# A change to a kernel

A Trainium2 kernel in raw Bass. Each change is traced through the code before it is run; then its result is given, and at the end why.

## The inputs

From the reference program:

~~~python
D_MODEL = 1024
BATCH = 1
SEQ = 256
DEPTH = 2
DEC_BATCH = 8
DEC_SEQ = 4
PAST_LEN = 1024
PAGE_SIZE = 128
N_AB = (DEPTH + 1) // 2
N_C = DEPTH // 2
MLA_HEADS = 8
Q_LORA = 384
KV_LORA = 256
NOPE_DIM = 64
ROPE_DIM = 32
QK_DIM = NOPE_DIM + ROPE_DIM
V_DIM = 64
ROPE_THETA = 10000.0
Q_BLOCK = 128
GLA_HEADS = 4
GLA_DK = 128
GLA_DV = 128
GLA_GATE_RANK = 16
GLA_TAU = 16.0
GLA_CHUNK = 64
S5_GROUP = 16
S5_GROUPS = D_MODEL // S5_GROUP
S5_STATE = 64
DT_MIN = 0.001
DT_MAX = 0.1
D_FF = 4 * D_MODEL
PLE_DIM = 256
EPS = 1e-6
IN_SPLITS = (Q_LORA, KV_LORA, ROPE_DIM, GLA_HEADS * GLA_DK, GLA_HEADS * GLA_DK,
             GLA_HEADS * GLA_DV, GLA_GATE_RANK, GLA_HEADS * GLA_DV)
IN_AB = sum(IN_SPLITS)
MIX_AB = MLA_HEADS * V_DIM + GLA_HEADS * GLA_DV
kernel_name = 'mla_gla_s5_hybrid_step'
~~~

The reference program's inputs, by name, type and shape:

~~~text
x_prompt: float32 [1, 256, 1024]
x_sample: float32 [8, 4, 1024]
cache_ckv: float32 [1, 80, 128, 256]
cache_kpe: float32 [1, 80, 128, 32]
state_gla: float32 [1, 8, 4, 128, 128]
state_s5_re: float32 [1, 8, 64, 64]
state_s5_im: float32 [1, 8, 64, 64]
page_table: int32 [8, 8]
p_prompt: float32 [2, 1, 256, 256]
p_sample: float32 [2, 8, 4, 256]
g_norm_ab: float32 [1, 1024]
w_in_ab: float32 [1, 1024, 2736]
g_qlat: float32 [1, 384]
w_uq: float32 [1, 384, 768]
g_kvlat: float32 [1, 256]
w_ukv: float32 [1, 256, 1024]
g_qh: float32 [1, 96]
g_kh: float32 [1, 96]
w_gla_a2: float32 [1, 16, 512]
b_gla_a: float32 [1, 512]
g_gla_o: float32 [1, 128]
w_out_ab: float32 [1, 1024, 1024]
g_norm_c: float32 [1, 1024]
s5_a_re: float32 [1, 64, 64]
s5_a_im: float32 [1, 64, 64]
s5_log_dt: float32 [1, 64]
s5_b_re: float32 [1, 64, 64, 16]
s5_b_im: float32 [1, 64, 64, 16]
s5_c_re: float32 [1, 64, 16, 64]
s5_c_im: float32 [1, 64, 16, 64]
s5_d: float32 [1, 1024]
w_glu: float32 [1, 1024, 2048]
g_norm_mlp: float32 [2, 1024]
w_up: float32 [2, 1024, 4096]
w_down: float32 [2, 4096, 1024]
g_norm_ple: float32 [2, 1024]
w_ple_gate: float32 [2, 1024, 1024]
w_ple_proj: float32 [2, 256, 1024]
~~~

## The kernel

This version passes the check below. Parts that the changes do not touch are left out, as marked.

~~~python
from contextlib import ExitStack
import numpy as np
import concourse.bass as bass
from concourse import mybir
F32 = mybir.dt.float32
F32R = mybir.dt.float32r
I32 = mybir.dt.int32
ALU = mybir.AluOpType
ACT = mybir.ActivationFunctionType
AX = mybir.AxisListType
P = 128
D, DB = 1024, 8
TP, NS, TS = 256, 8, 4
TN = NS * TS
T = TP + TN
H, NOPE, ROPE, VD = 8, 64, 32, 64
QK = NOPE + ROPE
QB, KB = 3, 2
PAGE, NPG, POOL = 128, 8, 80
NG = NS * NPG // 4
NP = NS * NPG // 2
SLOTS = 34
GH, GD, GC = 4, 128, 64
NCH = TP // GC
FB = 32
SB = 32
J = TP // TS + NS
# ... lines 28 to 30 left out
RING = 5
UNIT = 2048
NEG = -1e30
UNITS = (["cq01", "cq2kv0", "kv1x"] + ["gq0", "gq1", "gk0", "gk1", "gv0", "gv1", "gr0", "gr1"]
         + [f"out{i}" for i in range(4)]
         + [f"up0_{i}" for i in range(16)] + [f"down0_{i}" for i in range(16)] + ["proj0"] + [f"gate0_{i}" for i in range(4)]
# ... lines 37 to 44 stand in the diff
        out[name] = (at, n)
        at += n
    return out, at
# ... lines 48 to 50 left out
PARAM, NPARAM = lay([("g_ab", 8), ("g_mlp0", 8), ("g_ple0", 8), ("g_c", 8), ("g_mlp1", 8), ("g_ple1", 8),
                     ("g_qlat", 3), ("g_kvlat", 2), ("g_qh", 1), ("g_kh", 1), ("g_kpe", 1), ("g_o", 1),
                     ("s5_d", 32), ("a_re", 32), ("a_im", 32), ("log_dt", 32)])
AB, NAB = lay([("wuq", QB * H * QK), ("wuk", KB * 512), ("wuv", KB * 512), ("cqn", QB * T), ("ckvn", KB * T),
# ... lines 55 to 57 left out
S5A, NS5 = lay([("Bre", SB * 128), ("Bim", SB * 128), ("Cre", SB * 5 * 32), ("Cim", SB * 5 * 32), ("toep", SB * 128),
                ("a2", FB * T), ("coef", 20 * 32)])
NARENA = max(NAB, NS5)
class Groups:
    def __init__(self):
        self.of = {}
        self.order = {"main": 0, "side": 0}
        self.freed = [0] * 8
    def add(self, name, kind, readers=1):
        n = self.order[kind]
        bank = n % 4 + (4 if kind == "side" else 0)
        self.of[name] = (kind, bank, n + 1, self.freed[bank], readers)
# ... lines 70 to 87 left out
        for tt in range(3):
# ... lines 89 to 104 left out
    for tt in range(2):
# ... lines 106 to 123 left out
    for tt in range(3):
# ... lines 125 to 158 left out
    for L in range(2):
# ... lines 160 to 185 left out
def program(nc, ins, outs):
    g = plan()
    ctx = ExitStack()
    with ctx:
        sb = lambda name, n, dt=F32: ctx.enter_context(nc.sbuf_tensor(name, [P, n], dt))
# ... lines 191 to 202 stand in the diff
        hT = sb("hT", DB * T)
        sq = sb("sq", 4 * T)
        rs = sb("rs", T)
# ... lines 206 to 213 left out
        def view(buf, offset, size, **shape):
            v = buf[:, offset:offset + size]
            if shape:
                keys = list(shape)
                v = v.rearrange("p (" + " ".join(keys) + ") -> p " + " ".join(keys), **{k: shape[k] for k in keys})
            return v
# ... lines 220 to 222 left out
        prm = lambda name, **s: view(par, *PARAM[name], **s)
        bc = lambda ap, shape: ap.broadcast_to(shape)
        h3 = view(hT, 0, DB * T, b=DB, t=T)
        n3 = view(nT, 0, DB * T, b=DB, t=T)
# ... lines 227 to 237 left out
        kh = ab("kh", h=H, t=T)
        gq = ab("gq", h=GH, t=T)
        gk = ab("gk", h=GH, t=T)
        gr = ab("gr", h=GH, t=T)
        gv = ab("gv", t=3, n=512)
        S = ab("S", k=NPG, b=NS, c=32)
        ksq = ab("ksq", s=2, h=H, n=NOPE)
# ... lines 245 to 249 left out
        kpe = ab("kpe", g=NG, k=PAGE)
        qbd = ab("qbd", b=NS, k=4, c=8)
        ga = ab("ga")
        kpen = ab("kpen")
# ... lines 254 to 256 left out
        lin = ab("lin")
        stat = ab("stat")
        kto, pgo, So = AB["temp"][0], AB["pages"][0], AB["S"][0]
# ... lines 260 to 266 stand in the diff
        at = kto
        def gtemp(size, **s):
            nonlocal at
            v = view(arena, at, size, **s)
# ... lines 271 to 277 left out
        kt = gtemp(GH * T, h=GH, t=T)
        qb = gq
        kd = gtemp(GH * T, h=GH, t=T)
# ... lines 281 to 287 stand in the diff
        s0 = [view(arena, AB["kh"][0], 1024, b=NS, v=GD), view(arena, AB["kh"][0] + 1024, 1024, b=NS, v=GD)]
        vmask = view(arena, AB["temp"][0] + 3 * 512 + 2 * GH * T, 1024, b=NS, v=GD)
        ebl = view(arena, AB["wuq"][0], GH * T, h=GH, t=T)
        ogt = view(arena, AB["wuq"][0] + GH * T, GH * T, h=GH, t=T)
# ... lines 292 to 298 left out
        Bre, Bim = s5("Bre", s=SB, i=4, c=32), s5("Bim", s=SB, i=4, c=32)
# ... lines 300 to 306 left out
        t16 = [view(arena, to0 + 3072 + 512 * i, 512, s=SB, c=16) for i in range(2)]
        a2hi = view(split["a2hi"], 0, FB * T, f=FB, t=T)
        a2lo = view(split["a2lo"], 0, FB * T, f=FB, t=T)
# ... lines 310 to 316 stand in the diff
        ustk = view(arena, a20, SB * J, s=SB, j=J)
        to = a20 + SB * J
        rcos, rsin, mag = (view(arena, to + SB * JP * i, SB * JP, s=SB, j=JP) for i in range(3))
        rt = [view(arena, to + SB * JP * 2 + 1024 * i, 1024) for i in range(2)]
# ... lines 321 to 334 left out
        def sems(names):
            return [sem(n) for n in names.split()]
# ... lines 337 to 348 stand in the diff
            "hi_ready unit_split n_hi n_split a_hi a_split p_hi p_split gate_ready pool_step rotation_ready turned_back toep_d x_ready")
        unit_in = [sem(f"unit_in{i}") for i in range(RING)]
# ... lines 351 to 361 left out
        def result(eng, name):
            kind, bank, n = g.of[name][:3]
            eng.wait_ge(main_ready if kind == "main" else side_ready, n)
            return PS[bank]
        def bank_of(name):
            return evacuated[g.of[name][1]]
        def copied(eng, name, n=None):
            _, bank, _, before, readers = g.of[name]
            eng.wait_ge(evacuated[bank], before + (readers if n is None else n))
        def unit_done(u):
            n = UNITS[u]
            last = {"cq01": "cq1", "cq2kv0": "ckv0", "kv1x": "kpe"}.get(n)
            if last is None:
                if n[:2] in ("gq", "gk", "gr"):
                    last = (n[:2], 2 * int(n[2]) + 1)
                elif n[:2] == "gv":
                    last = ("gv", int(n[2]), 2)
                elif n[:3] == "out":
                    last = ("out", 2 * int(n[3:]) + 1)
                elif n[:2] == "up":
                    last = ("up", int(n[2]), 2 * int(n[4:]) + 1)
                elif n[:4] == "down":
                    last = ("down", int(n[4]), int(n[6:]) // 2)
                elif n[:4] == "proj":
                    last = ("proj", int(n[4]), 7)
                elif n[:4] == "gate":
                    last = ("gate", int(n[4]), 2 * int(n[6:]) + 1)
                else:
                    last = ("glu_g", int(n[3:]))
            return g.of[last][2]
# ... lines 392 to 399 left out
        def stack(eng, tokens, half, done):
            eng.wait_ge(n_ready, 28 + 4 * half)
            for i in tokens:
                for q in range(4):
                    to, frm = stacked(i, q, half)
                    eng.dma_start(to, frm).then_inc(done[half], 16)
        def unstack(eng, tokens, half):
            for i in range(4 * half, 4 * half + 4):
                copied(eng, ("y5", i))
            for i in tokens:
                for q in range(4):
                    frm, to = stacked(i, q, half)
                    eng.dma_start(to, frm).then_inc(unstack_in[half], 16)
        @block.sync
        def _(sp):
# ... lines 415 to 432 left out
            first = U["up0_0"] + 1
# ... lines 434 to 448 left out
        def _(pool):
# ... lines 450 to 506 left out
            def link(ins):
                step[0] += 1
                ins.then_inc(pool_step, 1)
                pool.wait_ge(pool_step, step[0])
# ... lines 511 to 565 left out
        def _(pe):
            def bank(name):
                _, b, _, before, _ = g.of[name]
                if before:
                    pe.wait_ge(evacuated[b], before)
                return PS[b]
            def ready(ins, name):
                ins.then_inc(main_ready if g.of[name][0] == "main" else side_ready, 1)
            def unit(name):
                u = U[name]
                pe.wait_ge(unit_in[u % RING], 16 * (u // RING + 1))
                return ring[u % RING]
            def sumsq(k):
                ps = bank(("ss", k))
                for b in range(DB):
                    pe.wait_ge(sq_ready, 8 * k + b + 1)
                    mm = pe.matmul(ps[:, 0:T], o1024, sq3[:, b % 4], start=b == 0, stop=b == DB - 1)
                    if b == DB - 1:
                        ready(mm, ("ss", k))
                    else:
# ... lines 586 to 593 stand in the diff
                for k in range(blocks):
                    if wait:
                        wait(k)
                    xh, xl = rhs(k)
                    pe.matmul(ps[:, 0:T], wh[:, k, col:col + P], xh, start=first and k == 0, stop=False)
                    pe.matmul(ps[:, 0:T], wh[:, k, col:col + P], xl, start=False, stop=False)
                    mm = pe.matmul(ps[:, 0:T], wl[:, k, col:col + P], xh, start=False, stop=last and k == blocks - 1)
# ... lines 601 to 606 stand in the diff
                ps = bank(name) if first else PS[g.of[name][1]]
                wv = w[:, off:off + blocks * width].rearrange("p (k n) -> p k n", n=width)
                for k in range(blocks):
                    if wait:
                        wait(k)
                    mm = pe.matmul(ps[base:base + m, 0:T], wv[:, k, col:col + m], rhs(k), start=first and k == 0, stop=last and k == blocks - 1)
                if last:
                    ready(mm, name)
            nk = lambda k: n3[:, k]
            def norm_wait(k):
# ... lines 617 to 631 stand in the diff
                    copied(pe, f"cq{i}" if first == 0 else f"ckv{i}")
                    mm = pe.matmul(ps[:, 0:T], o1, sqlat[:, first + i], start=i == 0, stop=i == n - 1)
# ... lines 634 to 649 stand in the diff
            pe.wait_ge(ckpe_squared, 1)
            for i in range(NG):
                mm = pe.matmul(ps[:, 4 * i:4 * i + 4], kpesq[:, i], cst("page4"), start=i == 0, stop=i == NG - 1, skip_group_check=True)
            ready(mm, "kpss")
            perm = cst("perm")
            pe.wait_ge(ckpe_scaled, 1)
            for c in range(4):
# ... lines 657 to 665 stand in the diff
                ps = bank(("q", h))
                for k in range(QB):
                    mm = pe.matmul(ps[0:QK, 0:T], wuq[:, k, QK * h:QK * h + QK], cqn[:, k], start=k == 0, stop=k == QB - 1)
                ready(mm, ("q", h))
            pe.wait_ge(ckvn_ready, 1)
# ... lines 671 to 682 left out
            pe.wait_ge(kpeg_ready, 1)
            ready(pe.matmul(ps[64:96, 0:T], perm[64:96, 64:96], kh[64:96, 0], start=True, stop=True), "krot")
            for h in range(H):
                ps = bank(("kss", h))
                copied(pe, ("k", h))
                pe.wait_ge(kpe_squared, 1)
# ... lines 689 to 716 left out
            def values(h):
# ... lines 718 to 722 left out
                lo = 64 * (h % 2)
# ... lines 724 to 795 left out
            for h in range(GH):
                copied(pe, ("ktok", h))
                for half in range(2):
                    ps = bank(("gs", h, half))
                    lo = 64 * half
# ... lines 801 to 804 left out
            for h in range(GH):
# ... lines 806 to 812 left out
                for b in range(NS):
                    lo = TP + TS * b
# ... lines 815 to 876 left out
            for h in range(H):
                lo, co = 64 * (h % 2), TN * (h // 2)
# ... lines 879 to 889 left out
            def mlp(L):
                sumsq(1 + 3 * L)
                if L == 1:
# ... lines 893 to 899 stand in the diff
                            project_split(("down", L, i), w, 0, P, lambda k: (a2hi[:, 16 * half + k], a2lo[:, 16 * half + k]),
                                          (lambda k: pe.wait_ge(a_split, 16 * half + k + 1)) if i == 0 else None,
                                          blocks=16, first=half == 0, last=half == 1)
                    return
                for u in range(16):
                    w = unit(f"up{L}_{u}")
                    for c in range(2):
                        project(("up", L, 2 * u + c), w, P * c, P, 256, nk, norm_wait(1 + 3 * L) if u == 0 and c == 0 else None)
# ... lines 908 to 933 left out
            def ple(L):
                sumsq(2 + 3 * L)
                if L == 1:
                    wp = split_unit(f"proj{L}")
                    pe.wait_ge(p_split, 1)
                    for i in range(8):
# ... lines 940 to 946 stand in the diff
                for i in range(8):
                    project(("proj", L, i), wp, P * i, P, D, lambda k: p3[:, k], blocks=2)
                    if i % 2 == 0:
                        w = unit(f"gate{L}_{i // 2}")
                    project(("gate", L, i), w, P * (i % 2), P, 256, nk, norm_wait(2 + 3 * L) if i == 0 else None)
# ... lines 952 to 981 left out
            for i in range(-3, 8):
                if i + 3 < 8:
                    inputs(2 * i + 6)
                    inputs(2 * i + 7)
                if i >= 0:
# ... lines 987 to 993 stand in the diff
        @block.scalar
        def _(act):
            step = [0]
            def link(ins):
                step[0] += 1
                ins.then_inc(act_step, 1)
                act.wait_ge(act_step, step[0])
# ... lines 1001 to 1003 left out
            def square(k, b):
# ... lines 1005 to 1012 left out
                    act.activation(sq3[:, b % 4], h3[:, b], ACT.Square).then_inc(sq_ready, 1)
            def rsqrt(out, name, rows=P, scale=1.0):
                ps = result(act, name)
                link(act.activation(out, ps[0:rows, 0:T], ACT.Ln, scale=scale, bias=eps[0:rows, :]))
# ... lines 1017 to 1027 stand in the diff
            act.activation(kpen[64:96, :], ps[0:32, 0:T], ACT.Copy).then_inc(bank_of("kpe"), 1)
            act.wait_ge(ga_one, 1)
            act.activation(ga[0:16, :], ps[32:48, 0:T], ACT.Copy).then_inc(bank_of("kpe"), 1)
            copied(act, "kpe")
            act.activation(sq96k[64:96], bc(kpen[64:96, :].unsqueeze(1), [32, H, T]), ACT.Square).then_inc(kpe_squared, 1)
# ... lines 1033 to 1045 stand in the diff
            for h in range(H):
                ps = result(act, ("k", h))
                act.activation(sq96k[0:NOPE, h], ps[0:NOPE, 0:T], ACT.Square).then_inc(bank_of(("k", h)), 1)
            for h in range(H):
                rsqrt(r96[0:QK, h], ("qss", h), QK)
            act.wait_ge(qh_ready, 1)
            for h in range(H):
                rsqrt(r96[0:QK, h], ("kss", h), QK)
            for tt in range(2):
                ps = result(act, ("v", tt))
                act.activation(vtok[:, tt], ps[:, :], ACT.Copy).then_inc(bank_of(("v", tt)), 1)
            ps = result(act, "ctok")
            act.activation(ctok[0:TN, 0:256], ps[0:TN, 0:256], ACT.Copy).then_inc(bank_of("ctok"), 1)
# ... lines 1059 to 1062 left out
            def squared_keys(lo, hi):
                for n in range(2 * lo, 2 * hi):
# ... lines 1065 to 1068 left out
                    act.activation(ksq[:, n % 2].rearrange("p h n -> p (h n)"), ps[:, :], ACT.Square).then_inc(bank_of(name), 1)
# ... lines 1070 to 1098 left out
            act.activation(qt, dT, ACT.Exp, scale=1 / 16).then_inc(decay_ready, 1)
            squared_keys(10, 13)
            for h in range(GH):
                ps = result(act, ("ktok", h))
                act.activation(ktok[:, h, 0:TP], ps[:, 0:TP], ACT.Copy).then_inc(bank_of(("ktok", h)), 1)
                act.activation(ktok[0:TN, h, TP:384], ps[0:TN, TP:384], ACT.Copy).then_inc(bank_of(("ktok", h)), 1)
            squared_keys(13, 14)
            act.wait_ge(decay_ready, 4)
            for h in range(GH):
                ps = result(act, ("go", h))
                act.activation(dT[:, h], ps[:, 0:T], ACT.Square).then_inc(bank_of(("go", h)), 1)
# ... lines 1110 to 1113 left out
            def key_factors(c):
# ... lines 1115 to 1117 left out
                act.activation(r, r, ACT.Exp, scale=-0.5).then_inc(kfactor_ready, 1)
            def weights(c):
                copied(act, f"mB{c}")
                act.activation(S[:, :, 4 * c:4 * c + 4], S[:, :, 4 * c:4 * c + 4], ACT.Exp, scale=SCALE).then_inc(p_all, 1)
                new = ab("snew")[0:TN, P * c:P * c + P]
                act.activation(new, new, ACT.Exp, scale=SCALE).then_inc(p_all, 1)
# ... lines 1124 to 1127 left out
            squared_keys(22, NP)
            key_factors(1)
            weights(1)
# ... lines 1131 to 1149 stand in the diff
                    if unit_of:
                        hi_unit(unit_of(i) + 2)
                    ps = result(act, names[i])
# ... lines 1153 to 1155 left out
                    act.activation(e, ps[:, 0:T], ACT.Exp, scale=-1.0).then_inc(bank_of(names[i]), 1)
                    copied(act, names[i])
                    link(act.activation(e, e, ACT.Ln, bias=1.0))
                    act.activation(e, e, ACT.Exp, scale=-1.0).then_inc(gate_ready, 1)
# ... lines 1160 to 1164 left out
            act.activation(cf(0), prm("log_dt"), ACT.Exp).then_inc(s5_exp, 1)
# ... lines 1166 to 1168 left out
            act.activation(cf(4), cf(1), ACT.Exp).then_inc(s5_sin, 1)
            act.activation(cf(5), cf(2), ACT.Sin).then_inc(s5_sin, 1)
            act.activation(cf(6), cf(2), ACT.Sin, scale=0.5).then_inc(s5_sin, 1)
            table_with_exp_and_ln()
            act.wait_ge(s5_zero, 1)
            for e in range(4):
# ... lines 1175 to 1178 left out
                for r, dst in enumerate((Bre, Bim)):
                    for half in range(2):
                        lo = 64 * half
                        act.activation(dst[lo:lo + 64, :, 3 - e, 16 * half:16 * half + 16], src[r][lo:lo + 64], ACT.Copy).then_inc(b_copied, 1)
            for e in range(5):
# ... lines 1184 to 1187 left out
                for r, dst in enumerate((Cre, Cim)):
                    for half in range(2):
                        lo = 64 * half
                        act.activation(dst[lo:lo + 64, :, e, 16 * half:16 * half + 16], src[r][lo:lo + 64], ACT.Copy,
                                       scale=1.0 if r == 0 else -1.0).then_inc(c_copied, 1)
# ... lines 1193 to 1244 left out
            act.activation(phi, p3, ACT.Copy).then_inc(p_hi, 1)
# ... lines 1246 to 1252 left out
            n_hi_parts(lambda b: act.wait_ge(n_ready, 40 + b + 1))
            gates(16, [("gate", 1, i) for i in range(8)], lambda i: U[f"gate1_{i // 2}"])
        @block.vector
        def _(dve):
            step = [0]
            V = nc.vector
            def link(ins):
                step[0] += 1
                ins.then_inc(dve_step, 1)
                dve.wait_ge(dve_step, step[0])
            def norm(k, gain):
                copied(dve, ("ss", k))
                for b in range(DB):
                    if k == 3:
                        o, x, r = n3[:, b].rearrange("p (i j) -> p j i", i=TS), h3[:, b].rearrange("p (j i) -> p j i", i=TS), rs[:, :].rearrange("p (j i) -> p j i", i=TS)
                    else:
                        o, x, r = n3[:, b], h3[:, b], rs[:, :]
                    V.scalar_tensor_tensor(o, x, gain[:, b:b + 1], r, ALU.mult, ALU.mult).then_inc(n_ready, 1)
# ... lines 1271 to 1296 stand in the diff
            V.tensor_scalar(ab("kpe"), ab("kpe"), prm("g_kpe"), None, ALU.mult).then_inc(ckpe_scaled, 1)
            dve.wait_ge(ckpe_scaled, 1)
            kpc = ab("kpe", c=4, b=2, n=256)
            for c in range(4):
# ... lines 1301 to 1303 left out
                V.tensor_tensor(krt[:, c % 2], ps[:, :].rearrange("p (b n) -> p b n", b=2), bc(cst("sinC").unsqueeze(1), [P, 2, 256]), ALU.mult).then_inc(bank_of(("krotc", c)), 1)
                link(V.tensor_tensor(kpc[:, c], kpc[:, c], bc(cst("cosC").unsqueeze(1), [P, 2, 256]), ALU.mult))
                copied(dve, ("krotc", c))
# ... lines 1307 to 1315 stand in the diff
                copied(dve, ("q", h), 1)
                V.tensor_scalar(qh[0:QK, h], ps[0:QK, 0:T], prm("g_qh")[0:QK], None, ALU.mult).then_inc(bank_of(("q", h)), 1)
            copied(dve, "kpe")
            V.tensor_scalar(kh[64:96, 0], kpen[64:96, :], prm("g_kh")[64:96], None, ALU.mult).then_inc(kpeg_ready, 1)
            for h in range(H):
                ps = result(dve, ("k", h))
                copied(dve, ("k", h), 1)
                V.tensor_scalar(kh[0:NOPE, h], ps[0:NOPE, 0:T], prm("g_kh")[0:NOPE], None, ALU.mult).then_inc(bank_of(("k", h)), 1)
# ... lines 1324 to 1333 left out
            V.tensor_tensor(qh[0:QK], qh[0:QK], r96[0:QK], ALU.mult).then_inc(qh_ready, 1)
            ps = result(dve, "krot")
            V.tensor_tensor(tA[64:96], ps[64:96, 0:T], sinN, ALU.mult).then_inc(bank_of("krot"), 1)
            dve.wait_ge(kpeg_ready, 1)
# ... lines 1338 to 1342 left out
            V.tensor_tensor(kh[0:NOPE], kh[0:NOPE], r96[0:NOPE], ALU.mult).then_inc(kh_ready, 1)
            V.tensor_tensor(kh[64:96], r96[64:96], bc(tB[64:96].unsqueeze(1), [32, H, T]), ALU.mult).then_inc(kh_ready, 1)
            dve.wait_ge(qbd_zero, 2)
            for par2 in range(2):
                lo = 64 * par2
# ... lines 1348 to 1400 left out
            for c in range(NCH):
                lo = GC * c
                V.tensor_tensor(dT[:, :, lo:lo + GC], bT[:, :, lo:lo + GC], bc(bT[:, :, lo + GC // 2 - 1:lo + GC // 2], [P, GH, GC]), ALU.subtract)
                V.tensor_tensor(kd[:, :, lo:lo + GC], bc(bT[:, :, lo + GC - 1:lo + GC], [P, GH, GC]), bT[:, :, lo:lo + GC], ALU.subtract)
            for b in range(NS):
                lo = TP + TS * b
# ... lines 1407 to 1420 left out
            for h in range(GH):
                for c in range(NCH):
                    name = ("gs", h, c % 2)
                    ps = result(dve, name)
                    add = ps[:, P * (c // 2):P * (c // 2) + P]
# ... lines 1426 to 1509 left out
            def add_to_h(names, at=0):
                for i, n in enumerate(names, at):
                    ps = result(dve, n)
                    V.tensor_tensor(h3[:, i], h3[:, i], ps[:, 0:T], ALU.add).then_inc(bank_of(n), 1)
            def up(L, which):
                for i in which:
# ... lines 1516 to 1532 stand in the diff
                    if b < DB:
                        V.scalar_tensor_tensor(n3[:, b], h3[:, b], gain[:, b:b + 1], rs[:, :], ALU.mult, ALU.mult).then_inc(n_ready, 1)
                    if b:
                        n_lo(use, b - 1)
            def up_split(i):
                if i < FB:
# ... lines 1539 to 1541 left out
                    V.tensor_tensor(a2[:, i], a2[:, i], ps[:, 0:T], ALU.mult).then_inc(bank_of(("up", 1, i)), 1)
                if i:
                    dve.wait_ge(a_hi, i)
                    V.tensor_tensor(a2lo[:, i - 1], a2[:, i - 1], as_whole(a2hi[:, i - 1]), ALU.subtract).then_inc(a_split, 1)
            def gated(base, values, gates, permuted=False, unit_of=None):
                for i in range(8):
# ... lines 1548 to 1557 left out
                    V.tensor_tensor(h, h, x, ALU.add).then_inc(h_gated, 1)
# ... lines 1559 to 1654 left out
            for i in range(8):
                z = zq[i % 2]
                for j in range(2):
# ... lines 1658 to 1663 left out
                    V.tensor_tensor(z[:, :, two], v, bc(rcos[:, blk].unsqueeze(1), [P, 2, 2, JP]), ALU.mult).then_inc(bank_of(name), 1)
# ... lines 1665 to 1682 left out
            for o in range(2):
                link(V.tensor_tensor(xt[:, o], x0v, bc(M[:, o].unsqueeze(3), [P, 2, SB, NS]), ALU.mult))
            link(V.tensor_tensor(vs, vs, xt[:, :, 0], ALU.add))
# ... lines 1686 to 1695 stand in the diff
            dve.wait_ge(p_hi, 1)
            V.tensor_tensor(plo, p3, as_whole(phi), ALU.subtract).then_inc(p_split, 1)
# ... lines 1698 to 1704 stand in the diff
    def put(name, rows, a):
        at, n = CONST[name]
        c[rows, at:at + n] = a
# ... lines 1708 to 1736 left out
def arrays(a):
    a = {k: np.asarray(v) for k, v in a.items()}
    f = np.float32
    def blocks(w):
        k, n = w.shape
        return w.reshape(k // P, P, n).transpose(1, 0, 2).reshape(P, -1)
    def cols(v):
        return v.reshape(-1, P).T
    def units(w, width):
        return [blocks(w[:, i:i + width]) for i in range(0, w.shape[1], width)]
# ... lines 1747 to 1755 stand in the diff
    def layer(i):
        out = units(a["w_up"][i], 256)
        for n in range(8):
# ... lines 1759 to 1809 left out
def kernel(**inputs):
# ... lines 1811 to 1813 left out
    data = arrays(inputs)
    ins = {k: nc.dram_tensor(f"in_{k}", v.shape, mybir.dt.from_np(v.dtype), kind="ExternalInput").ap() for k, v in data.items()}
# ... lines 1816 to 1821 left out
    y, ckv, kpe = tokens(got["y"], DB), tokens(got["ckv"], KB), got["kpe"].T
# ... lines 1823 to 1829 left out
~~~

## The check

Each version is built for the chip and then run in the instruction-level simulator with its race detector on. The run must end, and the outputs must be finite and agree with the reference within bounds. A version can fail by a data race, a semaphore race, a deadlock, NaN or inf, wrong values, a read of memory that it has not written, or a refusal by the build. The simulator fills memory that was never written with NaN and refuses most reads of bytes that still belong to an earlier tile.

## Change 1, to the kernel above

~~~diff
--- before.py
+++ after.py
@@ -37,8 +37,9 @@
          + [f"glu{i}" for i in range(8)]
          + [f"up1_{i}" for i in range(16)] + [f"down1_{i}" for i in range(16)] + ["proj1"] + [f"gate1_{i}" for i in range(4)])
 U = {n: i for i, n in enumerate(UNITS)}
-SPLIT = U["glu0"]
-HI = 5
+SPLITS = [i for i in range(len(UNITS)) if i <= U["gr1"] or i >= U["glu0"]]
+NIN = U["gr1"] + 1
+HI = (3, 5)
 def lay(sizes):
     at, out = 0, {}
     for name, n in sizes:
@@ -191,12 +192,17 @@
         sem = lambda name: ctx.enter_context(nc.semaphore(name))
         shared = [(f"ring{i}", UNIT) for i in range(RING)] + [("nT", DB * T), ("pT", 2 * T), ("arena", NARENA)]
         with ExitStack() as names:
-            inside, used = ([("a2hi", FB * T)] + [(f"hi{i}", UNIT) for i in range(HI)] + [("nhi", DB * T), ("phi", 2 * T)]), S5A["Bre"][0]
+            inside, used = ([("a2hi", FB * T)] + [(f"hi{i}", UNIT) for i in range(HI[1])] + [("nhi", DB * T), ("phi", 2 * T)]), S5A["Bre"][0]
             assert used == 0
             used = sum(size for _, size in inside)
             inside += [("between", S5A["a2"][0] - used), ("a2lo", FB * T)]
             assert inside[-2][1] > 0
             split = {n: names.enter_context(nc.sbuf_tensor(f"{n}_split", [P, size], F32R)) for n, size in shared[:-1] + inside}
+        with ExitStack() as names:
+            inside = [("before", sum(size for _, size in shared[:-1]) + AB["temp"][0])] + [(f"in_hi{i}", UNIT) for i in range(HI[0])] + [("in_nhi", DB * T)]
+            assert HI[0] * UNIT <= AB["temp"][1]
+            for n, size in inside:
+                split[n] = names.enter_context(nc.sbuf_tensor(f"{n}_split", [P, size], F32R))
         whole = {n: sb(n, size) for n, size in shared}
         ring = [whole[f"ring{i}"] for i in range(RING)]
         nT, pT, arena = whole["nT"], whole["pT"], whole["arena"]
@@ -260,7 +266,7 @@
         sq96 = view(arena, kto, H * T, h=H, t=T)
         r96 = view(arena, kto + H * T, H * T, h=H, t=T)
         sq96k = view(arena, kto + 2 * H * T, H * T, h=H, t=T)
-        sqlat = view(arena, kto, 5 * T, b=5, t=T)
+        sqlat = view(arena, AB["kh"][0], 5 * T, b=5, t=T)
         vtok = view(arena, kto + 2 * H * T, 1024, t=2, n=512)
         patt = view(arena, kto, 2 * 384, s=2, n=384)
         pTt = view(arena, kto + 768, 2 * 384, s=2, n=384)
@@ -281,7 +287,7 @@
         ktok = view(arena, kto, GH * 384, h=GH, n=384)
         attm = bT
         assert at <= AB["ksq"][0], at
-        kpesq = view(arena, pgo, NG * PAGE, g=NG, k=PAGE)
+        kpesq = view(arena, AB["ksq"][0] + DB * T, NG * PAGE, g=NG, k=PAGE)
         krt = view(arena, So, 1024, c=2, b=2, n=256)
         wukT = view(arena, So + 1024, 1024, q=4, n=256)
         st = view(arena, AB["qh"][0], GH * 512, h=GH, c=4, v=GD)
@@ -310,7 +316,9 @@
         nlo = view(split["nT"], 0, DB * T, b=DB, t=T)
         plo = view(split["pT"], 0, 2 * T, b=2, t=T)
         lo_parts = [split[f"ring{i}"] for i in range(RING)]
-        hi_parts = [split[f"hi{i}"][:, :] for i in range(HI)]
+        in_nhi = view(split["in_nhi"], 0, DB * T, b=DB, t=T)
+        def hi_part(v):
+            return split[f"in_hi{v % HI[0]}"] if v < NIN else split[f"hi{(v - NIN) % HI[1]}"]
         nhi = view(split["nhi"], 0, DB * T, b=DB, t=T)
         phi = view(split["phi"], 0, 2 * T, b=2, t=T)
         as_whole = lambda ap: ap.bitcast(F32)
@@ -337,12 +345,12 @@
         (const_in, params_in, w_in, lin_in, p_in0, p_in1, kpe_in, table_in, wukT_in, s5raw_in, x0_in, out_done) = sems("const_in params_in w_in lin_in p_in0 p_in1 kpe_in table_in wukT_in s5raw_in x0_in  out_done")
         main_ready, side_ready, sumsq_step, atto_half = sems("main_ready side_ready sumsq_step atto_half")
         dve_step, act_step = sems("dve_step act_step")
-        (ones_set, ga_one, value_ones, qbd_zero, s5_zero, toep_zero, sq_ready, n_ready, cqn_ready, ckvn_ready, kpeg_ready, kpe_squared, kper_ready, qh_ready, kh_ready,
+        (ones_set, gr_gate, ga_one, value_ones, qbd_zero, s5_zero, toep_zero, sq_ready, n_ready, cqn_ready, ckvn_ready, kpeg_ready, kpe_squared, kper_ready, qh_ready, kh_ready,
          qbd_ready, qpe_ready, negmax_ready, p_exp, p_ready, softplus_ready, lg_ready, diff_ready, decay_ready, gla_ready,
          vmask_ready, gmix_ready, ckpe_squared, ckpe_scaled, ckpe_ready, m_ready, diag_ready, p_all, states_ready, ksum_ready, ssq_ready, kfactor_ready,
          gate_exp, h_gated, s5_exp, s5_sin, s5_lambda, s5_angle, b_power, c_power, b_copied, c_copied, pow_done, x_start, scan_ready,
          hi_ready, unit_split, n_hi, n_split, a_hi, a_split, p_hi, p_split, gate_ready, pool_step, rotation_ready, turned_back, toep_d, x_ready) = sems(
-            "ones_set ga_one value_ones qbd_zero s5_zero toep_zero sq_ready n_ready cqn_ready ckvn_ready kpeg_ready kpe_squared kper_ready qh_ready kh_ready "
+            "ones_set gr_gate ga_one value_ones qbd_zero s5_zero toep_zero sq_ready n_ready cqn_ready ckvn_ready kpeg_ready kpe_squared kper_ready qh_ready kh_ready "
             "qbd_ready qpe_ready negmax_ready p_exp p_ready softplus_ready lg_ready diff_ready decay_ready gla_ready "
             "vmask_ready gmix_ready ckpe_squared ckpe_scaled ckpe_ready m_ready diag_ready p_all states_ready ksum_ready ssq_ready kfactor_ready "
             "gate_exp h_gated s5_exp s5_sin s5_lambda s5_angle b_power c_power b_copied c_copied pow_done x_start scan_ready "
@@ -586,8 +594,9 @@
                         mm.then_inc(sumsq_step, 1)
             def split_unit(name):
                 u = U[name]
-                pe.wait_ge(unit_split, u - SPLIT + 1)
-                return hi_parts[(u - SPLIT) % HI], lo_parts[u % RING]
+                v = SPLITS.index(u)
+                pe.wait_ge(unit_split, v + 1)
+                return hi_part(v), lo_parts[u % RING]
             def project_split(name, w, col, width, rhs, wait=None, blocks=DB, last=True, first=True):
                 ps = bank(name) if first else PS[g.of[name][1]]
                 wh, wl = (x[:, 0:blocks * width].rearrange("p (k n) -> p k n", n=width) for x in w)
@@ -601,6 +610,7 @@
                 if last:
                     ready(mm, name)
             nsplit = lambda k: (nhi[:, k], nlo[:, k])
+            in_split = lambda k: (in_nhi[:, k], nlo[:, k])
             def split_wait(k):
                 return lambda b: pe.wait_ge(n_split, 8 * k + b + 1)
             def project(name, w, col, m, width, rhs, wait=None, base=0, off=0, blocks=DB, last=True, first=True):
@@ -617,15 +627,15 @@
                 return lambda b: pe.wait_ge(n_ready, 8 * k + b + 1)
             pe.wait_ge(ones_set, 4)
             sumsq(0)
-            w = unit("cq01")
-            project("cq0", w, 0, P, 256, nk, norm_wait(0))
-            project("cq1", w, P, P, 256, nk)
-            w = unit("cq2kv0")
-            project("cq2", w, 0, P, 256, nk)
-            project("ckv0", w, P, P, 256, nk)
-            w = unit("kv1x")
-            project("ckv1", w, 0, P, 176, nk)
-            project("kpe", w, 128, 48, 176, nk)
+            w = split_unit("cq01")
+            project_split("cq0", w, 0, 256, in_split, split_wait(0))
+            project_split("cq1", w, P, 256, in_split)
+            w = split_unit("cq2kv0")
+            project_split("cq2", w, 0, 256, in_split)
+            project_split("ckv0", w, P, 256, in_split)
+            w = split_unit("kv1x")
+            project_split("ckv1", w, 0, 256, in_split)
+            project_split("kpe", w, P, 256, in_split)
             for name, first, n in (("cqss", 0, QB), ("ckvss", QB, KB)):
                 ps = bank(name)
                 for i in range(n):
@@ -634,16 +644,19 @@
                 ready(mm, name)
             for n in ("gq", "gk"):
                 for u in range(2):
-                    w = unit(f"{n}{u}")
+                    w = split_unit(f"{n}{u}")
                     for c in range(2):
-                        project((n, 2 * u + c), w, P * c, P, 256, nk)
+                        project_split((n, 2 * u + c), w, P * c, 256, in_split)
             for u in range(2):
-                w = unit(f"gv{u}")[:, 0:2048].rearrange("p (k n) -> p k n", n=256)
+                wh, wl = (x[:, 0:2048].rearrange("p (k n) -> p k n", n=256) for x in split_unit(f"gv{u}"))
                 for tt in range(3):
-                    m = P if tt < 2 else TN
+                    lo = P * tt if tt < 2 else T - P
                     ps = bank(("gv", u, tt))
                     for k in range(DB):
-                        mm = pe.matmul(ps[0:m, 0:256], n3[:, k, tt * P:tt * P + m], w[:, k], start=k == 0, stop=k == DB - 1)
+                        xh, xl = in_nhi[:, k, lo:lo + P], nlo[:, k, lo:lo + P]
+                        pe.matmul(ps[:, 0:256], xh, wh[:, k], start=k == 0, stop=False)
+                        pe.matmul(ps[:, 0:256], xh, wl[:, k], start=False, stop=False)
+                        mm = pe.matmul(ps[:, 0:256], xl, wh[:, k], start=False, stop=k == DB - 1)
                     ready(mm, ("gv", u, tt))
             ps = bank("kpss")
             pe.wait_ge(const_in, 16)
@@ -657,9 +670,9 @@
                 ps = bank(("krotc", c))
                 ready(pe.matmul(ps[:, :], perm, kpe[:, 4 * c:4 * c + 4].rearrange("p g k -> p (g k)"), start=True, stop=True), ("krotc", c))
             for u in range(2):
-                w = unit(f"gr{u}")
+                w = split_unit(f"gr{u}")
                 for c in range(2):
-                    project(("gr", 2 * u + c), w, P * c, P, 256, nk)
+                    project_split(("gr", 2 * u + c), w, P * c, 256, in_split)
             pe.wait_ge(w_in, 16)
             pe.wait_ge(cqn_ready, 1)
             for h in range(H):
@@ -893,7 +906,7 @@
                     for u in range(16):
                         w = split_unit(f"up{L}_{u}")
                         for c in range(2):
-                            project_split(("up", L, 2 * u + c), w, P * c, 256, nsplit, split_wait(1) if u == 0 and c == 0 else None)
+                            project_split(("up", L, 2 * u + c), w, P * c, 256, nsplit, split_wait(2) if u == 0 and c == 0 else None)
                     for i in range(8):
                         for half in range(2):
                             w = split_unit(f"down{L}_{2 * i + half}")
@@ -940,7 +953,7 @@
                         project_split(("proj", L, i), wp, P * i, D, lambda k: (phi[:, k], plo[:, k]), blocks=2)
                         if i % 2 == 0:
                             w = split_unit(f"gate{L}_{i // 2}")
-                        project_split(("gate", L, i), w, P * (i % 2), 256, nsplit, split_wait(2) if i == 0 else None)
+                        project_split(("gate", L, i), w, P * (i % 2), 256, nsplit, split_wait(3) if i == 0 else None)
                     return
                 pe.wait_ge(p_in0, 16)
                 wp = unit(f"proj{L}")
@@ -987,7 +1000,7 @@
                     outputs(i)
             for i in range(8):
                 w = split_unit(f"glu{i}")
-                project_split(("glu_a", i), w, 0, 256, nsplit, split_wait(0) if i == 0 else None)
+                project_split(("glu_a", i), w, 0, 256, nsplit, split_wait(1) if i == 0 else None)
                 project_split(("glu_g", i), w, P, 256, nsplit)
             mlp(1)
             ple(1)
@@ -1017,11 +1030,31 @@
                 act.activation(out, out, ACT.Exp, scale=-0.5).then_inc(bank_of(name), 1)
             def table_with_exp_and_ln():
                 act.add_instruction(mybir.InstLoadActFuncSet(name=nc.get_next_instruction_name(), act_func_set_id=6, engine=mybir.EngineType.Activation))
+            parts = [0]
+            def hi_unit(u):
+                while parts[0] < len(SPLITS) and SPLITS[parts[0]] <= u:
+                    v = parts[0]
+                    parts[0] += 1
+                    slots, first = (HI[0], 0) if v < NIN else (HI[1], NIN)
+                    act.wait_ge(unit_in[SPLITS[v] % RING], 16 * (SPLITS[v] // RING + 1))
+                    if v - slots >= first:
+                        act.wait_ge(main_ready, unit_done(SPLITS[v - slots]))
+                    act.activation(hi_part(v)[:, :], ring[SPLITS[v] % RING][:, :], ACT.Copy).then_inc(hi_ready, 1)
+            def n_hi_parts(wait, to=nhi):
+                for b in range(DB):
+                    wait(b)
+                    act.activation(to[:, b], n3[:, b], ACT.Copy).then_inc(n_hi, 1)
+            def in_ahead(name):
+                hi_unit(min(U[name] + 2, NIN - 1))
             table_with_exp_and_ln()
             act.wait_ge(ones_set, 5)
             squares(0)
             rsqrt(rs[:, :], ("ss", 0))
+            hi_unit(0)
+            n_hi_parts(lambda b: act.wait_ge(n_ready, b + 1), in_nhi)
+            hi_unit(1)
             for i, n in enumerate(("cq0", "cq1", "cq2", "ckv0", "ckv1")):
+                in_ahead(("cq01", "cq01", "cq2kv0", "cq2kv0", "kv1x")[i])
                 ps = result(act, n)
                 act.activation(sqlat[:, i], ps[:, 0:T], ACT.Square).then_inc(bank_of(n), 1)
             ps = result(act, "kpe")
@@ -1033,13 +1066,21 @@
             rsqrt(tA, "cqss", scale=1.0 / (QB * P))
             rsqrt(tB, "ckvss", scale=1.0 / (KB * P))
             for i in range(GH):
+                in_ahead(f"gq{i // 2}")
                 ps = result(act, ("gq", i))
                 act.activation(gq[:, i], ps[:, 0:T], ACT.Copy, scale=float(GD) ** -0.5).then_inc(bank_of(("gq", i)), 1)
+            in_ahead("gk0")
+            in_ahead("gk1")
+            in_ahead("gv0")
             act.wait_ge(kpe_in, 16 * NS * NPG)
             act.activation(kpesq.rearrange("p g k -> p (g k)"), ab("kpe"), ACT.Square).then_inc(ckpe_squared, 1)
             for i in range(GH):
+                in_ahead("gv1")
                 ps = result(act, ("gr", i))
                 act.activation(gr[:, i], ps[:, 0:T], ACT.Exp, scale=-1.0).then_inc(bank_of(("gr", i)), 1)
+                copied(act, ("gr", i), 1)
+                link(act.activation(gr[:, i], gr[:, i], ACT.Ln, bias=1.0))
+                act.activation(gr[:, i], gr[:, i], ACT.Exp, scale=-1.0).then_inc(gr_gate, 1)
             for h in range(H):
                 ps = result(act, ("q", h))
                 act.activation(sq96[0:QK, h], ps[0:QK, 0:T], ACT.Square).then_inc(bank_of(("q", h)), 1)
@@ -1131,19 +1172,6 @@
             def relu(L, i):
                 ps = result(act, ("up", L, i))
                 act.activation(a2[:, i], ps[:, 0:T], ACT.Relu).then_inc(bank_of(("up", L, i)), 1)
-            parts = [0]
-            def hi_unit(u):
-                while parts[0] <= min(u - SPLIT, len(UNITS) - 1 - SPLIT):
-                    v = parts[0]
-                    parts[0] += 1
-                    act.wait_ge(unit_in[(v + SPLIT) % RING], 16 * ((v + SPLIT) // RING + 1))
-                    if v >= HI:
-                        act.wait_ge(main_ready, unit_done(v + SPLIT - HI))
-                    act.activation(hi_parts[v % HI], ring[(v + SPLIT) % RING][:, :], ACT.Copy).then_inc(hi_ready, 1)
-            def n_hi_parts(wait):
-                for b in range(DB):
-                    wait(b)
-                    act.activation(nhi[:, b], n3[:, b], ACT.Copy).then_inc(n_hi, 1)
             def gates(base, names, unit_of=None):
                 for i in range(8):
                     n = base + i
@@ -1271,26 +1299,49 @@
             dve.wait_ge(params_in, 16)
             for i in range(2):
                 dve.wait_ge(x_in[i], 16)
+            parts = [0]
+            def lo_unit(u):
+                while parts[0] < len(SPLITS) and SPLITS[parts[0]] <= u:
+                    v = parts[0]
+                    parts[0] += 1
+                    dve.wait_ge(hi_ready, v + 1)
+                    slot = SPLITS[v] % RING
+                    V.tensor_tensor(lo_parts[slot][:, :], ring[slot][:, :], as_whole(hi_part(v)[:, :]), ALU.subtract).then_inc(unit_split, 1)
+            def n_lo(k, b, of=nhi):
+                dve.wait_ge(n_hi, 8 * k + b + 1)
+                V.tensor_tensor(nlo[:, b], n3[:, b], as_whole(of[:, b]), ALU.subtract).then_inc(n_split, 1)
+            def in_ahead(name):
+                lo_unit(min(U[name] + 2, NIN - 1))
             norm(0, prm("g_ab"))
+            lo_unit(0)
+            for b in range(DB):
+                n_lo(0, b, in_nhi)
+            lo_unit(1)
             for i in range(3):
+                in_ahead(("cq01", "cq01", "cq2kv0")[i])
                 ps = result(dve, f"cq{i}")
                 copied(dve, f"cq{i}", 1)
                 V.tensor_scalar(cqn[:, i], ps[:, 0:T], prm("g_qlat")[:, i:i + 1], None, ALU.mult).then_inc(bank_of(f"cq{i}"), 1)
             for i in range(2):
+                in_ahead(("cq2kv0", "kv1x")[i])
                 ps = result(dve, f"ckv{i}")
                 copied(dve, f"ckv{i}", 1)
                 V.tensor_scalar(ckvn[:, i], ps[:, 0:T], prm("g_kvlat")[:, i:i + 1], None, ALU.mult).then_inc(bank_of(f"ckv{i}"), 1)
             for name, n, x, done in (("cqss", QB, cqn, cqn_ready), ("ckvss", KB, ckvn, ckvn_ready)):
                 copied(dve, name)
                 V.tensor_tensor(x, x, bc((tA if n == QB else tB).unsqueeze(1), [P, n, T]), ALU.mult).then_inc(done, 1)
+            in_ahead("gq0")
+            in_ahead("gq1")
             for i in range(GH):
+                in_ahead(f"gk{i // 2}")
                 ps = result(dve, ("gk", i))
                 V.tensor_copy(gk[:, i], ps[:, 0:T]).then_inc(bank_of(("gk", i)), 1)
             for u in range(2):
                 for tt in range(3):
-                    m = P if tt < 2 else TN
+                    in_ahead(f"gv{u}")
+                    m, lo = (P, 0) if tt < 2 else (TN, P - TN)
                     ps = result(dve, ("gv", u, tt))
-                    V.tensor_copy(gv[0:m, tt, 256 * u:256 * u + 256], ps[0:m, 0:256]).then_inc(bank_of(("gv", u, tt)), 1)
+                    V.tensor_copy(gv[0:m, tt, 256 * u:256 * u + 256], ps[lo:lo + m, 0:256]).then_inc(bank_of(("gv", u, tt)), 1)
             dve.wait_ge(const_in, 16)
             ps = result(dve, "kpss")
             V.tensor_copy(kpss.rearrange("p (h j b) -> p h j b", h=2, j=4), ps[:, 0:64].rearrange("p (b h j) -> p h j b", b=NS, h=2)).then_inc(bank_of("kpss"), 1)
@@ -1307,9 +1358,7 @@
                 V.tensor_tensor(kpc[:, c], kpc[:, c], krt[:, c % 2], ALU.add).then_inc(ckpe_ready, 1)
             for i in range(GH):
                 ps = result(dve, ("gr", i))
-                copied(dve, ("gr", i), 1)
-                link(V.tensor_scalar(gr[:, i], gr[:, i], 1.0, None, ALU.add))
-                link(V.reciprocal(gr[:, i], gr[:, i]))
+                dve.wait_ge(gr_gate, i + 1)
                 V.tensor_tensor(gr[:, i], gr[:, i], ps[:, 0:T], ALU.mult).then_inc(bank_of(("gr", i)), 1)
             for h in range(H):
                 ps = result(dve, ("q", h))
@@ -1516,17 +1565,6 @@
                     ps = result(dve, ("up", L, i))
                     copied(dve, ("up", L, i), 1)
                     V.tensor_tensor(a2[:, i], a2[:, i], ps[:, 0:T], ALU.mult).then_inc(bank_of(("up", L, i)), 1)
-            parts = [0]
-            def lo_unit(u):
-                while parts[0] <= min(u - SPLIT, len(UNITS) - 1 - SPLIT):
-                    v = parts[0]
-                    parts[0] += 1
-                    dve.wait_ge(hi_ready, v + 1)
-                    x = ring[(v + SPLIT) % RING]
-                    V.tensor_tensor(lo_parts[(v + SPLIT) % RING][:, :], x[:, :], as_whole(hi_parts[v % HI]), ALU.subtract).then_inc(unit_split, 1)
-            def n_lo(k, b):
-                dve.wait_ge(n_hi, 8 * k + b + 1)
-                V.tensor_tensor(nlo[:, b], n3[:, b], as_whole(nhi[:, b]), ALU.subtract).then_inc(n_split, 1)
             def norm_split(k, gain, use):
                 copied(dve, ("ss", k))
                 for b in range(DB + 1):
@@ -1686,10 +1724,10 @@
             V.tensor_tensor(vs, vs, xt[:, :, 1], ALU.add).then_inc(states_ready, 1)
             lo_unit(U["glu0"])
             for b in range(DB):
-                n_lo(0, b)
+                n_lo(1, b)
             lo_unit(U["glu2"])
             gated(8, [("glu_a", i) for i in range(8)], [("glu_g", i) for i in range(8)], permuted=True, unit_of=lambda i: U[f"glu{i}"])
-            norm_split(4, prm("g_mlp1"), 1)
+            norm_split(4, prm("g_mlp1"), 2)
             dve.wait_ge(out_done, 16 * (2 + GH + 2))
             for i in range(FB + 1):
                 up_split(i)
@@ -1698,7 +1736,7 @@
             for i in range(8):
                 lo_unit(U["down1_0"] + 2 * i + 3)
                 add_to_h([("down", 1, i)], i)
-            norm_split(5, prm("g_ple1"), 2)
+            norm_split(5, prm("g_ple1"), 3)
             gated(16, [("proj", 1, i) for i in range(8)], [("gate", 1, i) for i in range(8)], unit_of=lambda i: U[f"gate1_{i // 2}"])
 def constants():
     c = np.zeros((P, NCONST), np.float32)
@@ -1747,9 +1785,9 @@
     win = a["w_in_ab"][0]
     at = np.cumsum([0, 384, 256, 32, 512, 512, 512, 16, 512])
     cq, ckv, kpe, gq, gk, gv, ga, gr = (win[:, at[i]:at[i + 1]] for i in range(8))
-    third = blocks(np.concatenate([ckv[:, P:], kpe, ga], 1))
+    third = blocks(np.concatenate([ckv[:, P:], kpe, ga, np.zeros((D, 2 * P - P - 48), f)], 1))
     stream = [blocks(cq[:, 0:256]), blocks(np.concatenate([cq[:, 256:], ckv[:, :P]], 1)),
-              np.concatenate([third, np.zeros((P, UNIT - third.shape[1]), f)], 1)]
+              third]
     for w in (gq, gk, gv, gr):
         stream += units(w, 256)
     stream += units(a["w_out_ab"][0], 256)
~~~

### Trace

1. The hunks in order:
- `SPLIT`, `HI = 5` become `SPLITS`, `NIN = 11`, `HI = (3, 5)`.
- New F32R aliases `in_hi0..2` and `in_nhi`, laid from `AB["temp"][0]`.
- `sqlat` moves to `AB["kh"]`; `kpesq` moves to `AB["ksq"] + DB*T`.
- `hi_part(v)` replaces `hi_parts`; semaphore `gr_gate` is added in both name lists.
- PE: `split_unit` uses `SPLITS.index`; `in_split` is added; all input projections, `gv` included, become three-term split products; `n_split` indices move up by one.
- ACT: `hi_unit` and `n_hi_parts` move up, `in_ahead` is added, and the `gr` gate becomes Ln and Exp.
- DVE: `lo_unit` and `n_lo` move up, `gv` token tail is read from the last rows, and `gr` waits on `gr_gate`.
- Host: `third` is padded to width 256.

2. Unit indices: cq01=0, cq2kv0=1, kv1x=2, gq0=3, gq1=4, gk0=5, gk1=6, gv0=7, gv1=8, gr0=9, gr1=10. `SPLITS` is 0..10 and then glu0 onward. v=11 is glu0, and `(v - NIN) % 5` = 0 gives `hi0`. `unit_split` waits v+1, and DVE increments in v order. The first late unit waits 12, and it is DVE's twelfth increment. The counts agree.

3. Can the look-ahead deadlock? ACT at i=0 does v=2 with no slot wait. At i=2 it does v=3 and waits for `cq1`. At i=4 it does v=4 and waits for `ckv0`. v=5 waits for `kpe`, v=6 for gq1, v=7 for gq3, v=8 for gk1, v=9 for gk3, v=10 for `("gv",0,2)`. Each awaited product uses a unit at least two earlier, whose low part DVE has already been able to make: before gk0 DVE has waited `hi_ready` 6, 7 and 8, which ACT gives from gq i=0, gq i=2 and `in_ahead("gk0")`. DVE's v=10 needs ACT in the `gr` loop, which needs gv unit 7, whose parts exist. No cycle shows. The refill waits of the SP queue are left out.

4. `n_hi` and `n_split` counts: the input norm gives 1..8, the norm before glu 9..16 (`split_wait(1)`, `n_lo(1, b)`), mlp1 17..24 (index 2), and ple1 25..32 (index 3). DVE and PE agree.

5. `gv` tail: `lo = T - P` = 160, so the 32 last tokens, 256..287, fall in output rows 96..127. DVE reads `ps[96:128]` with `lo = P - TN` = 96 and writes partitions 0..31. The values are the right ones. Two products use `xh`, one uses `xl`, and all go to one bank with one start. This closes.

6. `kv1x`: `third` columns are 128 + 32 + 16 + 80 = 256, times 8 blocks = 2048 = UNIT. The kpe product now covers columns 128..255, so rows 0..31 are kpe and 32..47 are ga, as ACT reads them.

7. `gr`: ACT writes exp(-x), waits for its own increment through `copied(act, ..., 1)`, links the Ln, and then the last Exp increments `gr_gate`. DVE waits i+1 before it reads `gr` and the bank. The Trainium skill says that two engines on one bank and quadrant must be kept apart; ACT's bank read has finished by then. This closes.

8. The new aliases need byte ranges. Offsets are in columns from `kto = AB["temp"][0]`, with T = 288. `in_hi0` is 0..2048, `in_hi1` 2048..4096, `in_hi2` 4096..6144, and `in_nhi` 6144..8448. The F32R name "before" is the sum of the earlier shared sizes plus `AB["temp"][0]`, so the alias starts at exactly that arena column. Old users of the same columns, among others: `sq96` 0..2304, `r96` 2304..4608, `sq96k` 4608..6912. `sqlat` was moved away. Who writes the other three, and when?

9. `sq96` is written after `result(act, ("q", h))`. PE issues q after the `gr` products, and the skill states that matmuls complete in program order, so all reads of `in_hi*` and `in_nhi` are over. `r96` comes later still. Both close.

10. `sq96k` has two writers. `sq96k[0:NOPE, h]` follows `("k", h)`, which is late. The other is the unchanged line `act.activation(sq96k[64:96], bc(kpen[64:96, :]...), ACT.Square).then_inc(kpe_squared, 1)`. It stands right after `copied(act, "kpe")`, before the `rsqrt(tA, "cqss")` call and before the gq loop. It writes columns 4608..6912 on partitions 64..95. Columns 6144..6912 of that are `in_nhi` offset 0..768: blocks 0 and 1 whole, and block 2 up to column 192.

11. Is that write ordered with PE's reads of `in_nhi`? Of PE's products ACT has waited for none later than `kpe`. PE, after kpe, issues cqss and ckvss, which wait for `copied` on cq and ckv, and then `project_split(("gq", 0), ...)`, whose `rhs` is `in_nhi[:, k]` for k = 0..7. Nothing makes PE wait for `kpe_squared` there: the printed wait on it is in the `kss` loop. Bank reuse could at most bring in the evacuation of kpe, and that increment comes before the Square. ACT in turn does not wait for the gq, gk, gv or gr products before squaring. So a write and reads of the same SBUF bytes, on partitions 64..95, have nothing between them. If the write lands first, the products of gq onward use squared key values in place of normalized hidden ones.

12. The same range has a second effect. `in_hi2` is refilled with v=5 and v=8, covering 4608..6144 on all partitions after the Square, so `sq96k[64:96]` is overwritten for heads 0 to 5 (in part) before PE's kss reads it. ACT's write of v=5 waits only for its unit's load and for kpe ready, and is later in its own queue than the Square. That spoils the key norms on every schedule.

13. `kpesq` at `ksq + 2304` lies clear of `in_nhi`, since the assertion gives a temp of at least 6144 columns and ksq follows it. `sqlat` in the kh range (1440 of 2304 columns) is read by cqss and ckvss before kh is first written in the printed lines. Both close.

14. Weighing: counts, banks and look-ahead hold. The unmoved `sq96k[64:96]` write crosses live `in_nhi` reads with no wait, and wrong values would follow too. With a race detector on, the unordered write and read should be the first failure, with wrong values the fallback.

Verdict before the run: it fails with a data race (chance of passing: 3 in 100).

### Result

The version read memory that it had not written, or went out of bounds.

~~~text
RuntimeError: Attempt to read data for sbuf tensor in_nhi_split (id: 27) accessed memory that's potentially conflicting with
  - arena (line 191, 
~~~

## Trying a fix

Steps 10 to 12 found it. `in_nhi_split` names `in_nhi`, `arena` the buffer viewed by `sq96k`; line 191 is the tensor helper, and the message is cut. The Square must wait for every input product; before the `("k", h)` loop, the waits on `("q", h)` supply that.

~~~diff
--- before.py
+++ after.py
@@ -1063,5 +1063,4 @@
             act.activation(ga[0:16, :], ps[32:48, 0:T], ACT.Copy).then_inc(bank_of("kpe"), 1)
             copied(act, "kpe")
-            act.activation(sq96k[64:96], bc(kpen[64:96, :].unsqueeze(1), [32, H, T]), ACT.Square).then_inc(kpe_squared, 1)
             rsqrt(tA, "cqss", scale=1.0 / (QB * P))
             rsqrt(tB, "ckvss", scale=1.0 / (KB * P))
@@ -1085,4 +1084,5 @@
                 ps = result(act, ("q", h))
                 act.activation(sq96[0:QK, h], ps[0:QK, 0:T], ACT.Square).then_inc(bank_of(("q", h)), 1)
+            act.activation(sq96k[64:96], bc(kpen[64:96, :].unsqueeze(1), [32, H, T]), ACT.Square).then_inc(kpe_squared, 1)
             for h in range(H):
                 ps = result(act, ("k", h))
~~~

ACT now squares after all eight `("q", h)` results, which PE issues after the last `gr` product, so reads of `in_nhi` and the refill of `in_hi2` come before the write. PE needs `kpe_squared` only in the `kss` loop, so no printed wait closes a cycle. The main risk is left out: `in_nhi` may run past `temp` and `ksq` into the pages, whose loads are likely started by a wait that the change did not move. Chance of passing: 66 in 100.

The patched version passed the check.

The run confirms the order on the simulator; the patched version was not run on a chip. The patch cures the fault, and the page risk, a guess at left-out lines, did not show. "PE needs `kpe_squared` only in the `kss` loop" holds of the printed lines. Right after the `gr` loop would also do: `("gr", 3)` is already awaited there, and the `q` squares need not come first.

## Why change 1 failed

The check's text gives the rule: most reads of bytes that still belong to an earlier tile are refused. For gk0 the order is forced: PE waits for `unit_split` 6, DVE for `hi_ready` 6, and ACT makes that part after the Square. Before the change PE read `n3` in `nT`, so the Square met no live bytes. The values would be wrong on a chip too (not run): gk, gv and gr would use squared key values.

The trace in hindsight. Steps 10 and 11 found the cause. Step 14 went wrong in expecting "the unordered write and read" as "the first failure". Step 11 followed the waits only as far as gq: its "have nothing between them" does not hold for the gk, gv and gr reads, and step 14 took the kind of failure from it. Following `split_unit("gk0")` back to `in_ahead(f"gq{i // 2}")` shows that the gk0 read always follows the Square. The ownership rule was therefore certain to be broken, and step 14 never weighed that rule.

Step 11 also says that bank reuse "could at most bring in the evacuation of kpe". `plan()` is not printed, and if a later gq product reuses the bank of cqss or ckvss, PE waits for an evacuation that ACT makes after the Square.

Step 12 is right: v = 5 and 8 overwrite 1536 columns of `sq96k`, five heads and a third of the sixth. The patched version mends this too, since ACT makes every `in_hi` fill before its Square. Step 13 is right that ksq follows temp: `lay` places the names one after another, and `assert at <= AB["ksq"][0]`, with `at` started at `kto`, puts ksq after the start of temp.

To carry over. When a new alias is laid over scratch, list every old write and read of that range that can meet the alias's life. Follow the semaphores to each later read, because a read that is ordered after a write under the other name, with no write of those bytes under its own name between, in most cases breaks the ownership check with no race needed.
